# A change to a kernel

A Trainium2 kernel in Tile. Each change is traced through the code before it is run; then its result is given, and at the end why.

## The inputs

From the reference program:

~~~python
D_MODEL = 1024
BATCH = 1
SEQ = 1024
DEPTH = 1
SSD_EXPAND = 2
D_INNER = SSD_EXPAND * D_MODEL
SSD_HEAD_DIM = 64
SSD_HEADS = D_INNER // SSD_HEAD_DIM
SSD_GROUPS = 4
SSD_HEADS_PER_GROUP = SSD_HEADS // SSD_GROUPS
SSD_STATE = 128
SSD_CONV = 4
SSD_CHUNK = 128
SSD_CONV_DIM = D_INNER + 2 * SSD_GROUPS * SSD_STATE
MLA_HEADS = 16
MLA_Q_LORA = 256
MLA_KV_LORA = 128
MLA_NOPE = 64
MLA_ROPE = 32
MLA_QK_DIM = MLA_NOPE + MLA_ROPE
MLA_V_DIM = 64
MLA_WIDTH = MLA_HEADS * MLA_V_DIM
ROPE_THETA = 10000.0
ATTN_Q_BLOCK = 128
D_FF = 2816
FFN_CONV = 3
NORM_EPS = 1e-6
OFF_Z = D_INNER
OFF_XBC = OFF_Z + SSD_CONV_DIM
OFF_DT = OFF_XBC + SSD_HEADS
OFF_QA = OFF_DT + MLA_Q_LORA
OFF_KVA = OFF_QA + MLA_KV_LORA
OFF_KR = OFF_KVA + MLA_ROPE
IN_COLS = OFF_KR + 2 * D_MODEL
kernel_name = "hybrid_ssd_mla_gated_convffn"
~~~

The reference program's inputs, by name, type and shape:

~~~text
x: float32 [1, 1024, 1024]
norm_mix_g: float32 [1, 1024]
w_in: float32 [1, 1024, 7616]
conv_ssd_w: float32 [1, 4, 3072]
conv_ssd_b: float32 [1, 3072]
dt_bias: float32 [1, 32]
a_log: float32 [1, 32]
d_skip: float32 [1, 32]
ssd_norm_g: float32 [1, 2048]
w_ssd_proj: float32 [1, 2048, 1024]
q_a_norm_g: float32 [1, 256]
w_uq: float32 [1, 256, 1536]
kv_a_norm_g: float32 [1, 128]
w_ukv: float32 [1, 128, 2048]
q_norm_g: float32 [1, 96]
k_norm_g: float32 [1, 96]
w_mla_proj: float32 [1, 1024, 1024]
gate_b: float32 [1, 2048]
w_o: float32 [1, 1024, 1024]
norm_ffn_g: float32 [1, 1024]
w_up: float32 [1, 1024, 5632]
conv_ffn_w: float32 [1, 3, 5632]
conv_ffn_b: float32 [1, 5632]
w_down: float32 [1, 2816, 1024]
~~~

## The kernel

This version passes the check below. Parts that the changes do not touch are left out, as marked.

~~~python
from contextlib import ExitStack
import numpy as np
import concourse.bass as bass
import concourse.tile as tile
from concourse import mybir
from concourse._compat import with_exitstack
F32 = mybir.dt.float32
F32R = mybir.dt.float32r
I32 = mybir.dt.int32
AF = mybir.ActivationFunctionType
ALU = mybir.AluOpType
AX = mybir.AxisListType
PSUM = bass.MemoryType.PSUM
P = 128
T = 1024
NT = T // P
D = 1024
KD = D // P
# ... lines 19 to 23 left out
FFT = 22
# ... lines 25 to 52 left out
    "100010000100000010001010010010021110111010310201001100000001011001011101012220000010000000010010"
    "001010010010021120111010510201001101000001021001011001120111100010000100000010001010010010031110"
    "110111100201001100001000011001011101021111200010000010000002000000000001000000000010000001000200"
    "00304203002204204204603630300e0f130b31036033033033039j0300b0b140731035062045053035h0u00d0s280731"
    "03007203406103b10cg29zd102080e"
)
WARM = 16
@with_exitstack
def tile_hybrid_layer(ctx: ExitStack, tc: tile.TileContext, x, cols, cons, w_main, w_small, w_uq, w_ukv,
                      w_ssd, w_mla, w_o, w_up, w_down, out, pace=PACE):
    nc = tc.nc
    V, S, G, PE = nc.vector, nc.scalar, nc.gpsimd, nc.tensor
    const = ctx.enter_context(tc.tile_pool(name="const", bufs=1))
    dram = ctx.enter_context(tc.tile_pool(name="dram", bufs=1, space=bass.MemoryType.DRAM))
    wpool = ctx.enter_context(tc.tile_pool(name="wpool", bufs=2))
    lt = ctx.enter_context(tc.tile_pool(name="lt", bufs=3))
    hp = ctx.enter_context(tc.tile_pool(name="hp", bufs=16))
# ... lines 70 to 75 stand in the diff
    g_d = dram.tile([2 * D, T], F32, name="g_d")
    m_d = dram.tile([D, T], F32, name="m_d")
    x2_d = dram.tile([T, D], F32, name="x2_d")
    cl = const.tile([P, NCOL], F32, name="cl")
    cn = const.tile([P, NCON], F32, name="cn")
    ident = cn[:, CC_ID:CC_ID + 128]
    tri = cn[:, CC_TRI:CC_TRI + 128]
    ones = cn[:, CC_ONE:CC_ONE + 128]
    hgb = const.tile([P, 16], F32, name="hgb")
    hds = const.tile([P, 16], F32, name="hds")
    qg = const.tile([P, 1], F32, name="qg")
    dtt = const.tile([P, NT, HEADS], F32, name="dtt")
    dte = const.tile([P, NT, HEADS], F32, name="dte")
    acum = const.tile([P, NT, HEADS], F32, name="acum")
    cdec = const.tile([P, NT, HEADS], F32, name="cdec")
    def col(c):
        return cl[:, c:c + 1]
    def hs_(half):
        return slice(half * 512, half * 512 + 512)
    def rsqrt_mean(dst, ss, n):
        w = dst.shape[1]
# ... lines 97 to 99 left out
        V.tensor_scalar(dst.bitcast(I32), v.bitcast(I32), 1, None, op0=ALU.logical_shift_right)
        V.tensor_scalar(dst.bitcast(I32), dst.bitcast(I32), -1.0, float(0x5F3759DF), op0=ALU.mult, op1=ALU.add)
        for _ in range(3):
            V.scalar_tensor_tensor(a, dst, -0.5, v, op0=ALU.mult, op1=ALU.mult)
            V.tensor_tensor(a, a, dst, op=ALU.mult)
            V.scalar_tensor_tensor(dst, a, 1.5, dst, op0=ALU.add, op1=ALU.mult)
    def behind(name):
        ins = nc.cur_bb.bb.instructions[-1]
        if name:
            tc.add_manual_dep(ins, name, mybir.DependencyInfo(
                mybir.DependencyClass.NoSync, mybir.DependencyReason.DATA), reason="order")
        return ins.name
    def split(raw, hi, lo, eng=None):
        S.copy(hi, raw)
        (eng or V).tensor_sub(lo, raw, hi.bitcast(F32))
    w_eng = [G]
    def load_split(src, n, hi, lo):
        raw = wpool.tile([P, 512], F32, name="wraw", bufs=2)[:, 0:n]
        nc.sync.dma_start(out=raw, in_=src)
        split(raw, hi, lo, w_eng[0])
# ... lines 120 to 128 left out
    def mm3(ps, a, b, first, last, **more):
        (ah, al), (bh, bl) = a, b
        PE.matmul(ps, lhsT=ah, rhs=bh, start=first, stop=False, **more)
        PE.matmul(ps, lhsT=ah, rhs=bl, start=False, stop=False, **more)
        PE.matmul(ps, lhsT=al, rhs=bh, start=False, stop=last, **more)
    def act_tile():
        return hp.tile([P, 2, 512], F32R, name="h")
    def load_act(src, r0, s):
        raw = lt.tile([P, 512], F32, name="lt")
        nc.sync.dma_start(out=raw, in_=src[r0:r0 + P, s])
        t = act_tile()
        split(raw, t[:, 0, :], t[:, 1, :])
# ... lines 141 to 148 left out
    def drain(gens):
        for g in gens:
            for _ in g:
# ... lines 152 to 154 left out
    def advance(n):
        while n > 0 and background:
            r = next(background[0], None)
            if r is None:
                background.pop(0)
# ... lines 160 to 163 left out
    def fill():
        i = places[0]
        places[0] += 1
        advance(int(pace[i], 36) if i < len(pace) else 0)
    def flush(left=0):
        while len(background) > left:
            for _ in background[0]:
                assert _
            background.pop(0)
    def norm(tiles, outs, pool, ss=None, junk=None, group=1, alternate=None):
        for i0 in range(0, 4, group):
# ... lines 175 to 185 left out
            V.tensor_scalar(v, st[:, 0, :], 1.0 / D, EPS, op0=ALU.mult, op1=ALU.add)
# ... lines 187 to 189 left out
            for _ in range(3):
# ... lines 191 to 200 left out
    def transposed(tiles, k, gcol, psp, name="tps"):
        ps = psp.tile([P, 512], F32, name=name)
        for i in range(4):
            PE.transpose(ps[:, i * P:(i + 1) * P], tiles[i][:, k * P:(k + 1) * P], ident)
        t = act_tile()
        S.activation(t[:, 0, :], ps, AF.Copy, scale=col(gcol + k))
        V.scalar_tensor_tensor(t[:, 1, :], ps, col(gcol + k), t[:, 0, :].bitcast(F32),
                               op0=ALU.mult, op1=ALU.subtract)
        return t
    mctx = ctx.enter_context(ExitStack())
    mp = mctx.enter_context(tc.tile_pool(name="mp", bufs=1))
    qah = mp.tile([P, 2, T], F32R, name="qah")
    qal = mp.tile([P, 2, T], F32R, name="qal")
    kvh = mp.tile([P, T], F32R, name="kvh")
    kvl = mp.tile([P, T], F32R, name="kvl")
    krr = mp.tile([P, NT, 32], F32, name="krr")
    krs = mp.tile([P, NT], F32, name="krs")
# ... lines 218 to 228 stand in the diff
        w = gate0[0] if ct == 0 else load_w(w_main[40 + ct], [P, KD, P])
        for half in range(2):
            while len(h[half]) < KD:
                yield False
            ps = lin_tile()
            yield from steps([w], h[half], ps, range(KD), KD)
            gt = lt.tile([P, 512], F32, name="lt")
            S.activation(gt, ps, AF.Tanh, bias=hgb[:, ct:ct + 1], scale=0.5)
            nc.sync.dma_start(out=g_d[ct * P:(ct + 1) * P, hs_(half)], in_=gt)
    pend = []
    def later():
        while pend:
            pend.pop(0)()
    def z_tiles(*cts):
        ws = [load_w(w_main[ct], [P, KD, P]) for ct in cts]
        for half in range(2):
            for w, ct in zip(ws, cts):
# ... lines 246 to 252 stand in the diff
                V.scalar_tensor_tensor(zt, zt, 1.0, ps, op0=ALU.add, op1=ALU.mult)
                later()
                nc.sync.dma_start(out=z_d[ct * P:(ct + 1) * P, hs_(half)], in_=zt)
    background += [gate_tile(c) for c in range(16)] + [z_tiles(c) for c in range(11)]
    bctx = ExitStack()
    bp = bctx.enter_context(tc.tile_pool(name="bp", bufs=1))
    bps = bctx.enter_context(tc.tile_pool(name="bps", bufs=2, space=PSUM))
    with tc.tile_pool(name="ap", bufs=2) as apool, tc.tile_pool(name="bls", bufs=4, space=PSUM) as bls:
        sm = bp.tile([P, NT, 448], F32, name="sm")
        sq = sm.rearrange("p a b -> p (a b)")
        sq = [sq[:, 1536:2560], sq[:, 2560:3584]]
        xs = [apool.tile([P, D], F32, name="xt", bufs=8) for _ in range(NT)]
        ws = [(bp.tile([P, 2, 448], F32R, name="shi", bufs=4), bp.tile([P, 2, 448], F32R, name="slo", bufs=4))
              for _ in range(4)]
        for t in range(4):
            (nc.sync if t % 2 == 0 else nc.scalar).dma_start(out=xs[t], in_=x[t * P:(t + 1) * P, :])
        nc.sync.dma_start(out=cl[:, 0:CG_CONVW], in_=cols[:, 0:CG_CONVW])
        nc.sync.dma_start(out=cn, in_=cons[:, 0:NCON])
        raws = []
        def small_load(k):
            raws.append(apool.tile([P, 448], F32, name="wsraw", bufs=3) if k % 5 > 1 else
# ... lines 274 to 280 left out
        def small_split(k):
            hi, lo = ws[k // 2]
            S.copy(hi[:, k % 2, :], raws[k])
            G.tensor_sub(lo[:, k % 2, :], raws[k], hi[:, k % 2, :].bitcast(F32))
# ... lines 285 to 293 left out
        for _ in range(WARM):
            PE.transpose(bps.tile([P, 512], F32, name="tps")[:, 0:P], ident, ident)
        n0, n1 = [norm(xs[i:i + 4], xs[i:i + 4], apool, junk=sq, group=4) for i in (0, 4)]
        for _ in range(4):
# ... lines 298 to 300 left out
        for half in range(2):
            tiles = xs[4 * half:4 * half + 4]
            banks = [bls.tile([P, 512], F32, name="bl") for _ in range(4)]
            for k in range(KD):
                if half:
                    fill()
                h[half].append(transposed(tiles, k, CG_MIX, bps))
                if not half:
                    for _ in range(1 if 1 < k < 6 else 2):
# ... lines 310 to 312 left out
                    else:
                        gate0.append(load_w(w_main[40], [P, KD, P]))
                if k:
                    if half:
                        fill()
                    small(half, k - 1, banks)
            if half:
                fill()
            small(half, KD - 1, banks)
            if not half:
                drain([n1])
                fill()
            for i in range(4):
                t = 4 * half + i
                S.copy(sm[:, t, :], banks[i][:, :448])
                junk = bp.tile([P, 384], F32, name="ljunk", bufs=1)
                S.activation(junk[:, 0:256], sm[:, t, 32:288], AF.Square, accum_out=ss[:, 0, t:t + 1])
                S.activation(junk[:, 256:384], sm[:, t, 288:416], AF.Square, accum_out=ss[:, 1, t:t + 1])
            if not half:
                G.tensor_scalar(hgb, cl[:, CG_GATEB:CG_GATEB + 16], 0.5, None, op0=ALU.mult)
                G.tensor_scalar(hds, cl[:, CG_DSKIP:CG_DSKIP + 16], 0.5, None, op0=ALU.mult)
                G.tensor_scalar(qg, col(CG_QG), QSCALE, None, op0=ALU.mult)
# ... lines 335 to 338 left out
    for half in range(2):
        ts_ = slice(4 * half, 4 * half + 4)
        V.tensor_tensor(sm[:, ts_, 32:288], sm[:, ts_, 32:288],
                        rr[:, 0, ts_].unsqueeze(2).broadcast_to([P, 4, 256]), op=ALU.mult)
        V.tensor_tensor(sm[:, ts_, 288:416], sm[:, ts_, 288:416],
                        rr[:, 1, ts_].unsqueeze(2).broadcast_to([P, 4, 128]), op=ALU.mult)
    for half in range(2):
        for b in range(3):
            fill()
            ps = bps.tile([P, 512], F32, name="tps")
            for i in range(4):
                PE.transpose(ps[:, i * P:(i + 1) * P], sm[:, half * 4 + i, 32 + b * P:32 + (b + 1) * P], ident)
            s = hs_(half)
# ... lines 352 to 361 left out
    for tab, c0 in ((rq, CG_QR), (rk, CG_KR)):
        g1 = cl[:, c0:c0 + 16].unsqueeze(1).broadcast_to([P, NT, 16])
        g2 = cl[:, c0 + 16:c0 + 32].unsqueeze(1).broadcast_to([P, NT, 16])
        G.tensor_tensor(tab[:, 0], cos, g1, op=ALU.mult)
        G.tensor_tensor(tab[:, 1], sin, g2, op=ALU.mult)
        G.tensor_tensor(tab[:, 2], sin, g1, op=ALU.mult)
        G.tensor_tensor(tab[:, 3], cos, g2, op=ALU.mult)
    kr = sm[:, :, 416:448]
    sq = bq.tile([P, NT, 32], F32, name="krsq")
    V.tensor_tensor(sq, kr, kr, op=ALU.mult)
    V.tensor_reduce(krs, sq, axis=AX.X, op=ALU.add)
    tmp = bq.tile([P, NT, 16], F32, name="krtmp")
    G.tensor_tensor(krr[:, :, 0:16], kr[:, :, 0:16], rk[:, 0], op=ALU.mult)
    G.tensor_tensor(tmp, kr[:, :, 16:32], rk[:, 1], op=ALU.mult)
    G.tensor_tensor(krr[:, :, 0:16], krr[:, :, 0:16], tmp, op=ALU.subtract)
    G.tensor_tensor(krr[:, :, 16:32], kr[:, :, 0:16], rk[:, 2], op=ALU.mult)
    G.tensor_tensor(tmp, kr[:, :, 16:32], rk[:, 3], op=ALU.mult)
    G.tensor_tensor(krr[:, :, 16:32], krr[:, :, 16:32], tmp, op=ALU.add)
# ... lines 380 to 382 left out
    V.tensor_tensor(v, sm[:, :, 0:32], cl[:, CG_DTB:CG_DTB + 32].unsqueeze(1).broadcast_to([P, NT, 32]),
                    op=ALU.add)
    V.tensor_scalar(e, v, -1.0, None, op0=ALU.mult)
    V.tensor_tensor(e, e, v, op=ALU.min)
    S.activation(e, e, AF.Exp)
    V.tensor_scalar(u, e, 2.0, None, op0=ALU.add)
    V.reciprocal(u, u)
    V.tensor_tensor(e, e, u, op=ALU.mult)
    V.tensor_tensor(u, e, e, op=ALU.mult)
# ... lines 392 to 394 left out
    V.scalar_tensor_tensor(dtt, dtt, 1.0, e, op0=ALU.add, op1=ALU.mult)
    V.tensor_scalar(v, v, 0.0, None, op0=ALU.max)
    V.scalar_tensor_tensor(dtt, dtt, 2.0, v, op0=ALU.mult, op1=ALU.add)
    ea = bq.tile([P, HEADS], F32, name="ea")
    S.activation(ea, cl[:, CG_ALOG:CG_ALOG + 32], AF.Exp)
    V.scalar_tensor_tensor(v, dtt, -1.0, ea.unsqueeze(1).broadcast_to([P, NT, 32]), op0=ALU.mult, op1=ALU.mult)
    va = v.rearrange("p t h -> p (t h)")
    fill()
    ps = bps.tile([P, 512], F32, name="tps")
    PE.matmul(ps[:, 0:256], lhsT=tri, rhs=va, start=True, stop=True)
    S.copy(acum.rearrange("p t h -> p (t h)"), ps[:, 0:256])
# ... lines 406 to 408 left out
    S.copy(tot, ps[:, 0:256])
# ... lines 410 to 412 left out
    V.tensor_scalar(dtt, dtt, 0.5, None, op0=ALU.mult)
    V.scalar_tensor_tensor(dte.rearrange("p t h -> p (t h)"), tot, 0.25, dtt.rearrange("p t h -> p (t h)"),
                           op0=ALU.mult, op1=ALU.mult)
    act_ = bq.tile([HEADS, T], F32, name="act_")
    for half in range(2):
        fill()
# ... lines 419 to 421 left out
        S.copy(act_[:, hs_(half)], ps[0:32, :])
    nc.sync.dma_start(out=ac_d, in_=act_)
    bctx.close()
    with tc.tile_pool(name="cp", bufs=2) as cp, tc.tile_pool(name="pss", bufs=4, space=PSUM) as pss, \
            tc.tile_pool(name="psv", bufs=2, space=PSUM) as psv:
        negw = cp.tile([P, 512], F32, name="negw", bufs=1)
        nc.sync.dma_start(out=negw, in_=cons[:, NCON + 256:NCON + 768])
        negt = cp.tile([P, P], F32, name="negt", bufs=1)
        V.tensor_scalar(negt, tri, -NEG, NEG, op0=ALU.mult, op1=ALU.add)
        nid = cp.tile([P, P], F32R, name="nid", bufs=1)
        V.tensor_scalar(nid, ident, -1.0, None, op0=ALU.mult)
        mcol = [cp.tile([P, 100], F32R, name=f"mc{hd}", bufs=1) for hd in range(2)]
# ... lines 434 to 437 left out
        def qkv_steps(pr):
            lo = cp.tile([P, 640], F32R, name="wql", bufs=1)
            hi = cp.tile([P, 640], F32R, name="wqh", bufs=1)
            load_split(w_uq[pr].rearrange("p k n -> p (k n)"), 384, hi[:, 0:384], lo[:, 0:384])
            load_split(w_ukv[pr], 256, hi[:, 384:640], lo[:, 384:640])
            vt = cp.tile([P, NT, 128], F32, name="vt")
            halves = []
            qkv[pr] = (halves, vt)
            for half in range(2):
                qk = cp.tile([P, 4, 4, 97], F32, name="qk")
                G.memset(qk[:, :, 0:2, 96:97], 0.0)
                G.memset(qk[:, :, 2:4, 96:97], 1.0)
                halves.append(qk)
                ss = cp.tile([P, 4, 4], F32, name="qss")
                for t in range(4):
# ... lines 453 to 458 left out
                    S.copy(qk[:, t, 0:2, 0:96], ps[:, 0:192].rearrange("p (h d) -> p h d", d=96))
                    V.tensor_copy(qk[:, t, 2:4, 0:64], ps[:, 192:320].rearrange("p (h d) -> p h d", d=64))
                    S.copy(vt[:, 4 * half + t, :], ps[:, 320:448])
                    if t % 2:
                        t2 = slice(t - 1, t + 1)
                        sqt = cp.tile([P, 512], F32, name="sqt", bufs=1)
# ... lines 465 to 472 left out
                V.tensor_tensor(ss[:, :, 2:4], ss[:, :, 2:4], krs[:, th].unsqueeze(2).broadcast_to([P, 4, 2]),
                                op=ALU.add)
                rr = cp.tile([P, 4, 4], F32, name="qrr")
                rsqrt_mean(rr.rearrange("p t h -> p (t h)"), ss.rearrange("p t h -> p (t h)"), 96)
                for hd in range(2):
                    G.tensor_tensor(qk[:, :, 2 + hd, 64:96], krr[:, th],
                                    rr[:, :, 2 + hd:3 + hd].broadcast_to([P, 4, 32]), op=ALU.mult)
                    V.tensor_tensor(qk[:, :, hd, 0:96], qk[:, :, hd, 0:96],
                                    rr[:, :, hd:hd + 1].broadcast_to([P, 4, 96]), op=ALU.mult)
                    V.tensor_tensor(qk[:, :, 2 + hd, 0:64], qk[:, :, 2 + hd, 0:64],
                                    rr[:, :, 2 + hd:3 + hd].broadcast_to([P, 4, 64]), op=ALU.mult)
                    x1 = qk[:, :, hd, 64:80]
                    x2 = qk[:, :, hd, 80:96]
                    ra = cp.tile([P, 4, 16], F32, name="ra")
                    rb = cp.tile([P, 4, 16], F32, name="rb")
                    G.tensor_tensor(ra, x1, rq[:, 2, th], op=ALU.mult)
                    G.tensor_tensor(rb, x2, rq[:, 1, th], op=ALU.mult)
                    G.tensor_tensor(x1, x1, rq[:, 0, th], op=ALU.mult)
                    G.tensor_tensor(x1, x1, rb, op=ALU.subtract)
                    G.tensor_tensor(x2, x2, rq[:, 3, th], op=ALU.mult)
                    G.tensor_tensor(x2, x2, ra, op=ALU.add)
# ... lines 494 to 496 left out
        def qk_transposed(pr, half, hd, kind):
            qk = qkv[pr][0][half]
# ... lines 499 to 502 left out
            th = cp.tile([97, 512], F32R, name=f"{kind}h{half}")
            tl = cp.tile([97, 512], F32R, name=f"{kind}l{half}")
            S.activation(th, ps[0:97], AF.Copy, scale=g)
            V.scalar_tensor_tensor(tl, ps[0:97], g, th.bitcast(F32), op0=ALU.mult, op1=ALU.subtract)
            qkvT[pr, half, hd, kind] = (th, tl)
        def maxima(pr, half, hd):
            qh = qkvT[pr, half, hd, "q"][0]
            nm = cp.tile([P, 2, 4], F32, name="nm")
            for i in range(4):
                n = (i + 1) * P
                for j in range(half + 1):
                    kh = qkvT[pr, j, hd, "k"][0]
# ... lines 515 to 533 left out
            S.copy(qh[96:97, :], ps[96:97, :])
            yield
        def key_block(pr, half, j, hd, accs):
            c0 = max(0, j - 4 * half) * P
            w = 512 - c0
            qh, ql = qkvT[pr, half, hd, "q"]
            kh, kl = qkvT[pr, j // 4, hd, "k"]
            ks = slice((j % 4) * P, (j % 4 + 1) * P)
            ps = bank()
            mm3(ps[:, 0:w], (kh[:, ks], kl[:, ks]), (qh[:, c0:512], ql[:, c0:512]), True, True)
            if j >= 4 * half:
                V.tensor_tensor(ps[:, 0:P], ps[:, 0:P], negt, op=ALU.add)
            e = cp.tile([P, 512], F32, name="e", bufs=6)
            S.activation(e[:, c0:512], ps[:, 0:w], AF.Exp)
            if j == 0:
                accs.append(cp.tile([P, 512], F32, name="acc"))
                S.copy(accs[hd], e)
            else:
                (V if hd else G).tensor_tensor(accs[hd][:, c0:512], accs[hd][:, c0:512], e[:, c0:512], op=ALU.add)
            return e
        def values(pr, j, es, c0, pv, first, last):
            vt = qkv[pr][1]
            for hd in range(2):
# ... lines 557 to 569 stand in the diff
                a = half * 512 + (c % 2) * 256
                nc.sync.dma_start(out=l_d[2 * pr + c // 2, a:a + 256], in_=lr[32 * c:32 * c + 1, 0:256])
        def chain(*gens):
            for g in gens:
                yield from g
        def transposes(pr, half):
            for kind in ("k", "q"):
                for hd in range(2):
                    qk_transposed(pr, half, hd, kind)
                    yield
        def both(pr, half):
            a, b = maxima(pr, half, 0), maxima(pr, half, 1)
            for _ in range(5):
                for g in (a, b):
                    next(g, None)
                    yield
        SIDE = [[1, 1, 1, 1, 1, 1, 1, 1, 2, 2, 2, 2], [1] * 10 + [0] * 1 + [2] * 7 + [0] * 6]
        def attention():
            for g, n in ((qkv_steps(0), 10), (transposes(0, 0), 4), (both(0, 0), 10)):
                for _ in range(n):
# ... lines 590 to 602 stand in the diff
                        side = chain(transposes(pr, 1), both(pr, 1))
                    elif pr + 1 < npair:
                        side = chain(qkv_steps(pr + 1), transposes(pr + 1, 0), both(pr + 1, 0))
                    else:
                        side = iter(())
                    todo = iter(SIDE[half])
                    def aside():
                        for _ in range(next(todo)):
                            fill()
                            next(side, None)
                    pv = psv.tile([P, 512], F32, name="pv")
                    accs = []
                    for j in range(4 * half + 4):
                        es = []
                        for hd in range(2):
                            fill()
# ... lines 619 to 633 stand in the diff
    ya0 = [None] * 16
    head = []
    with tc.tile_pool(name="dp", bufs=2) as dp, tc.tile_pool(name="psx", bufs=1, space=PSUM) as psx, \
            tc.tile_pool(name="psy", bufs=1, space=PSUM) as psy:
        chan = {}
        finished = [0]
        abcs, zts = [], []
        craws = [dp.tile([P, T + 3], F32, name="craw") for _ in range(2)]
        for raw in craws:
            G.memset(raw[:, 0:3], 0.0)
        turn = [0]
        def abc_load(n):
            if n < GROUPS * NT:
                g, c = divmod(n, NT)
                t = dp.tile([P, 8, P], F32, name="abc", bufs=3)
                nc.scalar.dma_start(out=t, in_=ac_d[8 * g:8 * g + 8, c * P:(c + 1) * P].partition_broadcast(P))
                abcs.append(t)
        def z_load(n):
            if n < GROUPS * NT:
                g, c = divmod(n, NT)
                t = dp.tile([P, 4, P], F32, name="zt")
                nc.scalar.dma_start(out=t, in_=z_d[4 * g * P:4 * (g + 1) * P, c * P:(c + 1) * P]
                                    .rearrange("(j p) t -> p j t", p=P))
                zts.append(t)
        def conv_tile(ct, c):
            w = load_w(w_main[16 + ct], [P, KD, P])
            raw = craws[turn[0] % 2]
            turn[0] += 1
            cw = CG_CONVW + 4 * ct
            for half in range(2):
                ps = lin_tile()
                yield from steps([w], h[half], ps, range(KD), KD)
                S.copy(raw[:, 3 + half * 512:3 + half * 512 + 512], ps)
                later()
            S.activation(c, raw[:, 3:T + 3], AF.Identity, bias=col(CG_CONVB + ct), scale=col(cw + 3))
            for k in range(3):
                V.scalar_tensor_tensor(c, raw[:, k:k + T], col(cw + k), c, op0=ALU.mult, op1=ALU.add)
            def silu():
                th = raw[:, 3:T + 3]
                S.activation(th, c, AF.Tanh, scale=0.5)
                V.scalar_tensor_tensor(c, th, 1.0, c, op0=ALU.add, op1=ALU.mult)
            pend.append(silu)
        def conv_group(g):
            for n in (16, 20):
                chan[n + g] = dp.tile([P, T], F32, name="chan", bufs=4)
                yield from conv_tile(n + g, chan[n + g])
            while finished[0] < g - 1:
                yield False
            chan[g] = dp.tile([P, 4, T], F32, name="xg")
            for j in range(4):
                yield from conv_tile(4 * g + j, chan[g][:, j, :])
        def ssd_inputs(g, c):
            Bt, Ct, xs = chan[16 + g], chan[20 + g], chan[g]
            cs = slice(c * P, (c + 1) * P)
            hs = slice(8 * g, 8 * g + 8)
            abc_load(g * NT + c + 1)
            abc = abcs.pop(0)
            xp = psx.tile([P, 512], F32, name="xp")
            for j in range(4):
                PE.transpose(xp[:, j * P:(j + 1) * P], xs[:, j, cs], ident)
            sp = psx.tile([P, 512], F32, name="sp")
            PE.matmul(sp[:, 0:P], lhsT=Bt[:, cs], rhs=Ct[:, cs], start=True, stop=True)
            if c < NT - 1:
                PE.transpose(sp[:, 256:384], Bt[:, cs], ident)
            sm = dp.tile([P, P], F32, name="sm_")
            V.scalar_tensor_tensor(sm, sp[:, 0:P], 0.25, tri, op0=ALU.mult, op1=ALU.mult)
            seg = dp.tile([P, 8, P], F32, name="seg")
            for hd in range(8):
# ... lines 702 to 708 stand in the diff
                            dtt[:, c, hs].unsqueeze(2).broadcast_to([P, 8, 64]), op=ALU.mult)
            xde = bt = None
            if c < NT - 1:
                xde = dp.tile([P, 512], F32, name="xde")
                V.tensor_tensor(xde.rearrange("p (h d) -> p h d", d=64), xv,
# ... lines 714 to 719 stand in the diff
            return abc, seg, xdt, xde, bt
        def ssd_state(g, c, inp, st):
            hs = slice(8 * g, 8 * g + 8)
            _, _, _, xde, bt = inp
            sn = psx.tile([P, 512], F32, name="sn")
            PE.matmul(sn, lhsT=bt, rhs=xde, start=True, stop=True)
            nst = dp.tile([P, 512], F32, name="st")
            if c == 0:
                S.copy(nst, sn)
            else:
                G.tensor_tensor(nst.rearrange("p (h d) -> p h d", d=64), st.rearrange("p (h d) -> p h d", d=64),
                                cdec[:, c, hs].unsqueeze(2).broadcast_to([P, 8, 64]), op=ALU.mult)
                V.tensor_tensor(nst, nst, sn, op=ALU.add)
            return nst
        def ssd_output(g, c, inp, st):
            abc, seg, xdt, _, _ = inp
            cs = slice(c * P, (c + 1) * P)
            yp = psy.tile([P, 512], F32, name="yp", bufs=2)
            for j in range(4):
                for e in range(2):
                    hd = 2 * j + e
                    PE.matmul(yp[64 * e:64 * e + 64, j * P:(j + 1) * P], lhsT=xdt[:, hd * 64:(hd + 1) * 64],
                              rhs=seg[:, hd, :], start=True, stop=c == 0)
                if c > 0:
                    for e in range(2):
                        hd = 2 * j + e
                        PE.matmul(yp[64 * e:64 * e + 64, j * P:(j + 1) * P], lhsT=st[:, hd * 64:(hd + 1) * 64],
                                  rhs=abc[:, hd, :], start=False, stop=True)
            x = chan[g]
            z_load(g * NT + c + 1)
            for j in range(4):
                V.scalar_tensor_tensor(x[:, j, cs], x[:, j, cs], hds[:, 4 * g + j:4 * g + j + 1],
# ... lines 752 to 766 stand in the diff
            yield
            for c in range(NT):
                inp = nxt
                nst = None
                if c < NT - 1:
                    nst = ssd_state(g, c, inp, st)
                    if c:
                        ssd_squares(g, c - 1)
                    yield
                    nxt = ssd_inputs(g, c + 1)
                    yield
                else:
                    ssd_squares(g, c - 1)
                ssd_output(g, c, inp, st)
                st = nst
                yield
        def ssd_finish(g, half):
            x, s = chan[g], hs_(half)
# ... lines 785 to 791 left out
            rr = dp.tile([P, 4], F32, name="grr")
            rsqrt_mean(rr, np_[:, 0:4], 512)
            yield
            yield
            np_ = psy.tile([P, 512], F32, name="np_")
            for i in range(4):
                PE.matmul(np_[:, i * P:(i + 1) * P], lhsT=rr[:, i:i + 1].broadcast_to([P, P]), rhs=ident,
                          start=True, stop=True)
            for j in range(4):
                V.scalar_tensor_tensor(x[:, j, s], x[:, j, s], col(CG_SSDG + 4 * g + j), np_,
                                       op0=ALU.mult, op1=ALU.mult)
                r0 = (4 * g + j) * P
                if g == GROUPS - 1 and half == 0:
                    t = act_tile()
                    split(x[:, j, s], t[:, 0, :], t[:, 1, :])
                    ya0[4 * g + j] = t
                else:
                    nc.sync.dma_start(out=y_d[r0:r0 + P, s], in_=x[:, j, s])
# ... lines 810 to 833 stand in the diff
                s = hs_(half)
                n = turn[0] = turn[0] + 1
                gt = dp.tile([P, 512], F32, name="rb", bufs=3) if n % 5 < 3 else \
                    dp.tile([P, T], F32, name="chan", bufs=4)[:, 0:512]
                nc.sync.dma_start(out=gt, in_=g_d[(8 + ct) * P:(9 + ct) * P, s])
# ... lines 839 to 845 stand in the diff
            for ct in range(4):
                yield from one(load_w(w_mla[ct], [P, KD, P]), ct, 0)
            for ct in range(4, 8):
                w = load_w(w_mla[ct], [P, KD, P])
                for half in range(2):
                    yield from one(w, ct, half)
            for ct in range(4):
                yield from one(load_w(w_mla[ct], [P, KD, P]), ct, 1)
                ya0[ct] = load_act(y_d, ct * P, hs_(0))
        def first_ssd_tile():
            ws = [load_w(w_ssd[0, kp], [P, KD, P]) for kp in range(2)]
            ps = lin_tile()
            head.append(ps)
            for k in range(4, 12):
                ya0[k] = load_act(y_d, k * P, hs_(0))
            order = [0, 1, 2, 3, 12, 13, 14, 15, 4, 5, 6, 7, 8, 9, 10, 11]
            for n, k in enumerate(order):
                while ya0[k] is None:
# ... lines 864 to 868 left out
        ls = dp.tile([P, P], F32, name="bt")
        lv = l_d.rearrange("h (c t) -> (h c) t", t=P)
        for n, _ in enumerate(conv_group(0)):
            if n == 17:
                nc.sync.dma_start(out=ls, in_=lv)
            if n == 33:
                name = [ins for ins in nc.cur_bb.bb.instructions if ins.engine == mybir.EngineType.DVE][-1].name
                V.reciprocal(ls, ls)
                behind(name)
                nc.sync.dma_start(out=lv, in_=ls)
        later()
        z_load(0)
        background.append(z_tiles(11))
        fins = []
        for g in range(GROUPS):
            if g + 1 < GROUPS:
                background += [conv_group(g + 1), z_tiles(*((12,), (13,), (14, 15))[g])]
            else:
                background += [mla_tiles()]
            advance(8 if g else 14)
            n = (106, 104, 128, 112)[g]
            for u, _ in enumerate(ssd_steps(g)):
# ... lines 891 to 898 stand in the diff
            if g + 1 < GROUPS:
                flush(1 if g < 2 else 0)
                later()
        w_eng[0] = V
        background.append(first_ssd_tile())
        while fins:
            advance(4)
            if next(fins[0], 0) == 0:
                fins.pop(0)
        flush()
    uctx = ExitStack()
    psd = uctx.enter_context(tc.tile_pool(name="psd", bufs=6, space=PSUM))
    upctx = uctx.enter_context(ExitStack())
    up = upctx.enter_context(tc.tile_pool(name="up", bufs=1))
    tpctx = ExitStack()
    flat = "p a b -> p (a b)"
# ... lines 915 to 927 left out
    def w_split(raw, hl, eng):
        hi, lo = [t[:, 0:raw.shape[1], :].rearrange(flat) for t in hl]
        r = raw.rearrange(flat)
        S.copy(hi, r)
        eng.tensor_sub(lo, r, hi.bitcast(F32))
        return hl
    def w_first(q):
        q.a = w_split(q.r1, w_tiles(0), G)
    def w_sums(q, t=None):
        q.s = t or up.tile([P, KD, P], F32, name="us", bufs=1)
        G.tensor_tensor(q.s[:, 0:4, :], q.r2[:, 0:4, :], q.r2[:, 4:8, :], op=ALU.add)
        G.tensor_tensor(q.s[:, 4:8, :], q.s[:, 0:4, :], q.r1[:, 0:4, :], op=ALU.subtract)
        G.tensor_tensor(q.r2[:, 0:4, :], q.r1[:, 0:4, :], q.r2[:, 0:4, :], op=ALU.subtract)
        G.tensor_tensor(q.r1[:, 4:8, :], q.r1[:, 4:8, :], q.s[:, 4:8, :], op=ALU.subtract)
    def w_second(q, eng=None):
        q.b = w_split(q.s, w_tiles(1), eng or G)
# ... lines 944 to 950 left out
    with tc.tile_pool(name="ep", bufs=2) as ep:
        x2b = []
        with tc.tile_pool(name="em", bufs=2) as em:
# ... lines 954 to 966 left out
            def quarter(name, i, v, t, eng):
                hi, lo = [t[:, n, :].rearrange("p (i c) -> p i c", c=P) for n in range(2)]
                S.copy(hi, v)
                eng.tensor_sub(lo, v, hi.bitcast(F32))
                BQ[name][i] = t
            pairs = [Pair() for _ in range(3)]
# ... lines 973 to 975 left out
            def hp_tiles():
                return [act_tile().rearrange("p a (b c) -> p (a b) c", c=P) for _ in range(2)]
            for half in range(2):
                if half:
                    w_raw(q0)
                    w_raw(q1)
                s = hs_(half)
                ya = ya0 if half == 0 else [load_act(y_d, k * P, s) for k in range(16)]
                ms = []
                for ct in range(8):
                    gt = em.tile([P, 512], F32, name="gt")
                    nc.scalar.dma_start(out=gt, in_=g_d[ct * P:(ct + 1) * P, s])
                    mt = em.tile([P, 512], F32, name="mt")
                    nc.scalar.dma_start(out=mt, in_=m_d[ct * P:(ct + 1) * P, s])
                    if half == 0 and ct == 0:
                        ps = head[0]
                    else:
                        ps = lin_tile()
# ... lines 994 to 1000 stand in the diff
                if half:
                    x0 = [x2b[0][:, i, :] for i in range(4)]
                    drain([norm(x0, x0, ep, x2ss[0])])
                big = ep.tile([P, 4, D], F32, name="x2")
                x2b.append(big)
                for i in range(4):
                    r0 = (half * 4 + i) * P
                    nc.sync.dma_start(out=big[:, i, :], in_=x[r0:r0 + P, :])
                sq4 = ep.tile([P, 4, 4], F32, name="sq4")
                x2ss.append(sq4)
                nq = 0
                for cq in range(4):
                    banks = [bank6() for _ in range(4)]
                    qs = slice(cq * 256, (cq + 1) * 256)
                    for kp in range(2):
                        wh, wl = load_w(w_o[cq, kp], [P, 4, 256])
# ... lines 1017 to 1026 left out
                        for i in range(4):
# ... lines 1028 to 1033 left out
                            if kp:
                                V.tensor_tensor(big[:, i, qs], ps, big[:, i, qs], op=ALU.add)
                                junk = em.tile([P, 256], F32, name="junk", bufs=1)
# ... lines 1037 to 1039 left out
                            if half and i % 2 and nq < KD:
                                quarter("11" if nq < 4 else "21", nq % 4, h2_raw(nq, 0), act_tile(), G)
# ... lines 1042 to 1045 left out
        tp = tpctx.enter_context(tc.tile_pool(name="tp", bufs=12, side="right"))
        a_d = dram.tile([FFT * P, T], F32, name="a_d")
        def product(ps, hl, c0, name, first, last):
            hi, lo = hl
            for i in range(4):
                b = BQ[name][i]
                mm3(ps, (hi[:, c0 + i, :], lo[:, c0 + i, :]), (b[:, 0, :], b[:, 1, :]), first and i == 0, last and i == 3,
# ... lines 1053 to 1059 left out
        def gate_row(q):
            q.ug = up.tile([P, T + 2], F32, name="ug", bufs=2)
            G.memset(q.ug[:, 0:2], 0.0)
        def c11(q):
            s1 = lt.tile([P, 512], F32, name="lt")
            S.copy(s1, q.x)
# ... lines 1066 to 1069 left out
        def p6(q, sums=True):
            drain([product(q.x, q.b, 4, "t2", False, True)])
            q.s2 = lt.tile([P, 512], F32, name="lt")
            S.copy(q.s2, q.x)
            if sums:
                both_sums(q)
        def both_sums(q):
            q.q = lt.tile([P, 512], F32, name="lt")
# ... lines 1078 to 1081 left out
        def value_row(q):
            q.uv = ux[0].tile([P, T + 2], F32, name="uv", bufs=2)
            G.memset(q.uv[:, 0:2], 0.0)
# ... lines 1085 to 1087 left out
        def conv(q, kind, u):
            c = ux[0].tile([P, T], F32, name=f"uc{kind}", bufs=2 - kind)
            ct = kind * FFT + q.j
            cw = CG_FW + 3 * ct
            S.activation(c, u[:, 2:T + 2], AF.Identity, bias=col(CG_FB + ct), scale=col(cw + 2))
            for k in range(2):
                V.scalar_tensor_tensor(c, u[:, k:k + T], col(cw + k), c, op0=ALU.mult, op1=ALU.add)
# ... lines 1095 to 1113 left out
        S.copy(bh.rearrange(flat), q1.s.rearrange(flat))
# ... lines 1115 to 1123 left out
        def low(left=0):
            while len(late) > left:
                lo, v, hi, name, i, t = late.pop(0)
                V.tensor_sub(lo, v, hi.bitcast(F32))
                BQ[name][i] = t
        def job(name, i, v, t, minuend=None, subtrahend=None):
# ... lines 1130 to 1132 left out
            S.copy(hi, v)
            late.append((lo, v, hi, name, i, t))
# ... lines 1135 to 1177 left out
        V.tensor_tensor(q0.q, q0.y, q0.q, op=ALU.add)
# ... lines 1179 to 1182 left out
        V.tensor_tensor(q1.q, q1.y, q1.q, op=ALU.add)
# ... lines 1184 to 1193 left out
    for q in (q0, q1):
        value_row(q)
        S.copy(q.uv[:, 514:1026], q.q)
# ... lines 1197 to 1205 left out
    first = []
    def first_acts(k):
        raw = up.tile([P, KD, P], F32, name=f"ur{1 + k % 2}", bufs=2).rearrange(rows)
        nc.sync.dma_start(out=raw, in_=a_d[k * P:(k + 1) * P, :])
        first.append([tp.tile([P, 2, 512], F32R, name="tq").rearrange(rows) for _ in range(2)])
        split(raw, *first[k])
# ... lines 1212 to 1255 left out
    with tc.tile_pool(name="fp", bufs=6) as fp:
        for ch in range(2):
            banks = [bank6() if t < 6 else lin_tile() for t in range(NT)]
            xrs = []
            for kp in range(FFT // 2):
                wh, wl = load_w(w_down[ch, kp], [P, 2, 512])
                if kp == FFT // 2 - 2:
                    for t in range(NT):
                        xrs.append(fp.tile([P, 512], F32, name="xr", bufs=8))
                        nc.sync.dma_start(out=xrs[t], in_=x2_d[t * P:(t + 1) * P, ch * 512:(ch + 1) * 512])
                pair = []
                for k in range(2 * kp, 2 * kp + 2):
                    if ch == 0 and k < 4:
                        pair.append(first[k])
                        continue
                    ar = fp.tile([P, T], F32, name="ar")
                    nc.sync.dma_start(out=ar, in_=a_d[k * P:(k + 1) * P, :])
                    hi = hp.tile([P, T], F32R, name="h")
                    lo = hp.tile([P, T], F32R, name="h")
                    split(ar, hi, lo)
                    pair.append((hi, lo))
                last = kp == FFT // 2 - 1
                order = [(k, t) for t in range(NT) for k in range(2)] if last else \
                    [(k, t) for k in range(2) for t in range(NT)]
                for k, t in order:
                    hi, lo = pair[k]
                    tk = slice(t * P, (t + 1) * P)
                    mm3(banks[t], (hi[:, tk], lo[:, tk]), (wh[:, k, :], wl[:, k, :]), kp == 0 and k == 0, last and k == 1)
                    if last and k == 1:
# ... lines 1285 to 1299 left out
def _cols(v):
    return v.reshape(-1, P).T
def _layout(inputs):
# ... lines 1303 to 1310 left out
    def row(v):
        return np.broadcast_to(v[None, :], (P, v.shape[0]))
# ... lines 1313 to 1331 left out
    ang = np.arange(T, dtype=f)[:, None] * inv[None, :].astype(f)
    r["cons"] = np.ascontiguousarray(np.concatenate([
        np.eye(P, dtype=f),
# ... lines 1335 to 1353 left out
def kernel(**inputs):
# ... lines 1355 to 1358 left out
    for name, v in _layout(inputs).items():
        arrays[f"in_{name}"] = v
        args.append(nc.dram_tensor(f"in_{name}", v.shape, F32, kind="ExternalInput").ap())
    o = nc.dram_tensor("out_0", (T, D), F32, kind="ExternalOutput").ap()
# ... lines 1363 to 1365 left out
    return r.results[0]["out_0"].reshape(1, T, D)
~~~

## The check

Each version is built for the chip and then run in the instruction-level simulator with its race detector on. The run must end, and the outputs must be finite and agree with the reference within bounds. A version can fail by a data race, a semaphore race, a deadlock, NaN or inf, wrong values, a read of memory that it has not written, or a refusal by the build. The simulator fills memory that was never written with NaN and refuses most reads of bytes that still belong to an earlier tile. Tile gives a tile its slot at its first write; tiles of one tag take their slots in the order in which the code first writes them, while other ready work may be reordered; a deadlock over slots is found when the kernel is built. The race detector takes semaphore waits and drains, with what follows from them, as order. Queue order serves between TensorE's matmuls and transposes, except in the row-tile case below; on another engine it does not order a compute instruction's write after an earlier compute instruction's read, whatever the distance. It also counts as data races, when nothing orders them, two engines on one PSUM bank and 32-partition quadrant, reads included; two matmuls from different row tiles of one tiling mode into one bank and quadrant; and two Pool instructions in which different Q7 cores both read or both write the same 16 partitions, the cores being counted from each operand's start partition. A wait on an engine's compute instruction covers its earlier compute instructions. Most reads of SBUF or PSUM bytes last written under another tensor's name are refused, padding included.

## Change 1, to the kernel above

~~~diff
--- before.py
+++ after.py
@@ -70,6 +70,7 @@
     pl = ctx.enter_context(tc.tile_pool(name="pl", bufs=2, space=PSUM))
     ac_d = dram.tile([HEADS, T], F32, name="ac_d")
     at_d = dram.tile([D, T], F32, name="at_d")
+    as_d = dram.tile([D, 2, T], F32R, name="as_d")
     l_d = dram.tile([MH, T], F32, name="l_d")
     y_d = dram.tile([2 * D, T], F32, name="y_d")
     z_d = dram.tile([2 * D, T], F32, name="z_d")
@@ -218,11 +219,9 @@
     rq = mp.tile([P, 4, NT, 16], F32, name="rq")
     h = [[], []]
     at = []
-    def load_at(k, s, pool, name):
-        raw = pool.tile([P, 512], F32, name=name, bufs=3)
-        nc.sync.dma_start(out=raw, in_=at_d[k * P:(k + 1) * P, s])
+    def load_at(k, s):
         t = act_tile()
-        split(raw, t[:, 0, :], t[:, 1, :])
+        nc.sync.dma_start(out=t, in_=as_d[k * P:(k + 1) * P, :, s])
         return t
     gate0 = []
     def gate_tile(ct):
@@ -246,7 +245,7 @@
                 ps = lin_tile()
                 for k, _ in enumerate(steps([w], h[half], ps, range(KD), KD)):
                     if half and cts[-1] == 15 and k % 2 == 0:
-                        at.append(load_at(len(at), hs_(0), dp, "rb"))
+                        at.append(load_at(len(at), hs_(0)))
                     yield True
                 zt = lt.tile([P, 512], F32, name="lt")
                 S.activation(zt, ps, AF.Tanh, scale=0.5)
@@ -557,13 +556,13 @@
                 PE.matmul(pv[hd * 64:(hd + 1) * 64, c0:512], lhsT=vt[:, j, hd * 64:(hd + 1) * 64],
                           rhs=es[hd][:, c0:512], start=first, stop=last)
         def output(pr, half, accs, pv):
-            ao = cp.tile([P, 512], F32, name="ao", bufs=1)
-            S.copy(ao, pv)
-            nc.sync.dma_start(out=at_d[pr * P:(pr + 1) * P, hs_(half)], in_=ao)
             ps = bank()
             for c in range(4):
                 PE.matmul(ps[32 * c:32 * c + 32, 0:256], lhsT=ones[:, 0:32],
                           rhs=accs[c // 2][:, (c % 2) * 256:(c % 2) * 256 + 256], start=True, stop=True)
+            ao = cp.tile([P, 512], F32, name="ao", bufs=1)
+            S.copy(ao, pv)
+            nc.sync.dma_start(out=at_d[pr * P:(pr + 1) * P, hs_(half)], in_=ao)
             lr = cp.tile([P, 512], F32, name="e", bufs=6)
             S.copy(lr[0:97, 0:256], ps[0:97, 0:256])
             for c in range(4):
@@ -590,13 +589,16 @@
                     fill()
                     next(g, None)
             queue = []
-            def value_step():
-                pr, half, j, es, pv, accs = queue.pop(0)
-                last = j == 4 * half + 3
-                values(pr, j, es, max(0, j - 4 * half) * P, pv, j == 0, last)
+            def value_steps():
+                done = [queue.pop(0) for _ in range(2)]
+                last = done[1][2] == 4 * done[1][1] + 3
                 if last:
                     fill()
+                for pr, half, j, es, pv, accs in done:
+                    values(pr, j, es, max(0, j - 4 * half) * P, pv, j == 0, j == 4 * half + 3)
+                if last:
                     output(pr, half, accs, pv)
+            units = 0
             for pr in range(npair):
                 for half in range(2):
                     if half == 0:
@@ -619,15 +621,17 @@
                             es.append(key_block(pr, half, j, hd, accs))
                             aside()
                         queue.append((pr, half, j, es, pv, accs))
+                        units += 1
+                        if units > 2:
+                            fill()
                         if len(queue) > 2:
-                            fill()
-                            value_step()
+                            value_steps()
                         aside()
                     for _ in side:
                         fill()
-            while queue:
-                fill()
-                value_step()
+            fill()
+            fill()
+            value_steps()
         attention()
         flush()
     mctx.close()
@@ -702,7 +706,6 @@
                 S.activation(seg[:, hd, :], abc[:, hd, :], AF.Relu, bias=acum[:, c, 8 * g + hd:8 * g + hd + 1],
                              scale=-1.0)
             S.activation(seg, seg, AF.Exp, scale=-1.0)
-            V.tensor_tensor(seg, seg, sm.unsqueeze(1).broadcast_to([P, 8, P]), op=ALU.mult)
             xv = xp.rearrange("p (h d) -> p h d", d=64)
             xdt = dp.tile([P, 512], F32, name="xdt")
             V.tensor_tensor(xdt.rearrange("p (h d) -> p h d", d=64), xv,
@@ -714,6 +717,7 @@
                                 dte[:, c, hs].unsqueeze(2).broadcast_to([P, 8, 64]), op=ALU.mult)
                 bt = dp.tile([P, P], F32, name="bt")
                 V.tensor_copy(bt, sp[:, 256:384])
+            V.tensor_tensor(seg, seg, sm.unsqueeze(1).broadcast_to([P, 8, P]), op=ALU.mult)
             if c > 0:
                 S.activation(abc, abc, AF.Exp)
                 V.tensor_tensor(abc, abc, Ct[:, cs].unsqueeze(1).broadcast_to([P, 8, P]), op=ALU.mult)
@@ -752,15 +756,16 @@
                                        yp[:, j * P:(j + 1) * P], op0=ALU.mult, op1=ALU.add)
             V.scalar_tensor_tensor(x[:, :, cs], zts.pop(0), 0.5, x[:, :, cs], op0=ALU.mult, op1=ALU.mult)
         sums = {}
-        squared = [None]
+        squared = [None, None]
         def ssd_squares(g, c):
             if c % 4 == 0:
                 sums[g, c // 4] = dp.tile([P, 512], F32, name="sqs")
             sq = dp.tile([P, 4, P], F32, name="sq_", bufs=1)
             S.activation(sq, chan[g][:, :, c * P:(c + 1) * P], AF.Square)
+            squared[0] = behind(None)
             G.tensor_tensor(sq[:, 0:2, :], sq[:, 0:2, :], sq[:, 2:4, :], op=ALU.add)
             G.tensor_tensor(sums[g, c // 4][:, (c % 4) * P:(c % 4 + 1) * P], sq[:, 0, :], sq[:, 1, :], op=ALU.add)
-            squared[0] = behind(None)
+            squared[1] = behind(None)
         def ssd_steps(g):
             st = None
             nxt = ssd_inputs(g, 0)
@@ -810,24 +815,36 @@
             if half:
                 finished[0] = g + 1
             yield
-        loaded, stores = [], []
-        def normalize(n):
-            if stores:
-                nc.sync.dma_start(out=stores[0][0], in_=stores[0][1])
-                stores.pop()
-            if loaded:
-                raw, rb, dst = loaded.pop()
+        normed = {}
+        def normalize(v):
+            def parts(first):
+                n, r = divmod(v - first, 4)
+                return normed.get(n) if r == 0 else None
+            if parts(7):
+                raw, rb, dst = normed.pop((v - 7) // 4)
+                nc.sync.dma_start(out=dst[:, 1, :], in_=raw.bitcast(F32R))
+            if parts(6):
+                raw, rb, dst = parts(6)
+                nc.sync.dma_start(out=dst[:, 0, :], in_=rb.bitcast(F32R))
+                G.tensor_sub(raw.bitcast(F32R), raw, rb)
+                behind(squared[1])
+            if parts(5):
+                raw, rb, dst = parts(5)
+                S.copy(rb.bitcast(F32R), raw)
+                behind(squared[0])
+            if parts(4):
+                raw, rb, dst = parts(4)
                 G.tensor_tensor(raw, raw, rb, op=ALU.mult)
-                behind(squared[0])
-                stores.append((dst, raw))
-            if n < 16:
-                k, s = n // 2, hs_(n % 2)
+                behind(squared[1])
+            n, r = divmod(v - 1, 4)
+            if r == 0 and n < 16:
+                k, s = n % 8, hs_(n // 8)
                 raw = dp.tile([P, 512], F32, name="rb", bufs=3)
                 rb = dp.tile([P, 512], F32, name="nb")
                 nc.sync.dma_start(out=raw, in_=at_d[k * P:(k + 1) * P, s])
                 for hd in range(2):
                     nc.sync.dma_start(out=rb[64 * hd:64 * hd + 64, :], in_=l_d[2 * k + hd, s].partition_broadcast(64))
-                loaded.append((raw, rb, at_d[k * P:(k + 1) * P, s]))
+                normed[n] = raw, rb, as_d[k * P:(k + 1) * P, :, s]
         def mla_tiles():
             at1 = []
             def one(w, ct, half):
@@ -839,7 +856,7 @@
                 ps = lin_tile()
                 for k, _ in enumerate(steps([w], (at, at1)[half], ps, range(KD), KD)):
                     if len(at1) < 8 and k % 4 == 0:
-                        at1.append(load_at(len(at1), hs_(1), lt, "lt"))
+                        at1.append(load_at(len(at1), hs_(1)))
                     yield True
                 V.scalar_tensor_tensor(gt, gt, 1.0, ps, op0=ALU.add, op1=ALU.mult)
                 nc.sync.dma_start(out=m_d[ct * P:(ct + 1) * P, s], in_=gt)
@@ -891,8 +908,7 @@
                 advance((u + 1) * n // 23 - u * n // 23)
                 if (u % 2 or u == 0) and fins and next(fins[0], 0) == 0:
                     fins.pop(0)
-                if u % 3 == 1 and (g < 2 or g == 2 and u < 5):
-                    normalize(8 * g + u // 3)
+                normalize(23 * g + u)
                 if u == 14:
                     fins.append(ssd_finish(g, 0))
             fins.append(ssd_finish(g, 1))
@@ -994,7 +1010,8 @@
                         drain([steps([load_w(w_ssd[ct, kp], [P, KD, P]) for kp in range(2)], ya, ps, range(16), 16)])
                     V.scalar_tensor_tensor(gt, gt, 1.0, ps, op0=ALU.add, op1=ALU.mult)
                     V.tensor_tensor(gt, gt, mt, op=ALU.add)
-                    m = em.tile([P, 2, 512], F32R, name="m", bufs=8)
+                    m = em.tile([P, 2, 512], F32R, name="ma", bufs=3) if ct < 3 else \
+                        em.tile([P, 2, 512], F32R, name="m", bufs=5)
                     S.mul(m[:, 0, :], gt, 0.5)
                     V.scalar_tensor_tensor(m[:, 1, :], gt, 0.5, m[:, 0, :].bitcast(F32), op0=ALU.mult, op1=ALU.subtract)
                     ms.append(m)
~~~

### Trace

1. The diff, in order.
- A DRAM tile `as_d` [D, 2, T] in F32R is added.
- `load_at` loses its F32 staging tile and `split`, and DMAs straight from `as_d` into an F32R `act_tile`. Its callers drop their pool and tag (`rb`, `lt`).
- `output` runs the four sum matmuls before the `ao` copy.
- `value_step` becomes `value_steps`, which pops two queue entries; `units` counts the fills.
- The `seg` by `sm` multiply moves after the `bt` copy.
- `squared` becomes two names, one on ScalarE and one on Pool.
- `normalize` becomes a staged pipeline over v, using tags `rb` and `nb` and storing both halves to `as_d`.
- It is called on every unit with `23 * g + u`.
- The `m` tiles split into `ma` (3) and `m` (5).

2. `value_steps` pairing. A half has 4 or 8 values of j. After j0 the queue is 1, after j1 it is 2, and after j2 it is 3, so j0 and j1 are popped and j2 stays. After j3 it is 2. At the next half's j0 it is 3, and j2 and j3 are popped. Both entries always come from one half, since each half is even, so `last` and the loop variables passed to `output` name the right half. After the final half two entries remain and the closing call takes both. Every `pv` gets its start at j == 0 and its stop at 4 * half + 3.

3. Could slots deadlock there? Tag `e` has 6 slots. At the new j0, four old tiles (j2, j3) and two new ones are live, which is six. `lr` comes seventh, after the value matmuls in the code; those matmuls read old `es` that are already written, so a slot frees. Tag `acc` has the pool's 2 slots. The new half's `S.copy(accs[hd], e)` is traced ahead of the old `output`, so it needs the old accumulators released. The releasing sum matmuls read only old `accs` and take a bank; the new key banks are freed by their Exps, which do not need the new accumulator. The sums do not read `ao`, so that release comes without the `ao` copy. No cycle shows in the printed lines.

4. `fill` count. The old code filled once per unit from the third on, once before each output, and twice at the end. The new code has `units > 2`, the same output fill, and two final fills. The totals match.

5. The `seg` move. The readers of `seg` are in `ssd_output`, after `ssd_inputs` returns; `sm` and `seg` are both still held. `xdt`, `xde` and `bt` do not read `seg`. Closed.

6. Trips of `normalize`. Printed yields of `ssd_steps` give one at the start, three for each of seven c, and one for the last: 23, so u runs 0..22 and v runs 0..91. At v = 1, n = 0 loads. v = 4 multiplies, v = 5 copies the high part into `rb` and loads n = 1, v = 6 stores the high part and subtracts, v = 7 stores the low part and pops. Negative quotients such as v = 3 look up key -1 and get None. The last, n = 15, loads at v = 61 and finishes at v = 67. Two entries at most are live, within `nb`'s two and `rb`'s three slots. `gt` shares `rb` only in `mla_tiles`, appended at g = 3 (v = 69).

7. Are `as_d`'s bytes written before they are read? With `k, s = n % 8, hs_(n // 8)`, half 0 is n = 0..7 and ends at v = 35. `z_tiles(14, 15)` is appended at g = 2, from v = 46, and reads half 0. Half 1 ends at v = 67, before `mla_tiles` reads it. Every row, both planes and both halves are written under that name first.

8. `behind` edges. `squared[0]` names the Square on ScalarE and is used after `S.copy`; `squared[1]` names the Pool add and is used after Pool instructions. Each names an instruction traced earlier, or None, which adds nothing. No cycle follows.

9. `ma` and `m` hold 3 + 5 = 8 tiles of 4 KiB, the former `m` total, and ct < 3 fills `ma` exactly once per half.

10. Operands of the new DMAs. The lines are `nc.sync.dma_start(out=dst[:, 0, :], in_=rb.bitcast(F32R))`, the same for `raw`, and `nc.sync.dma_start(out=t, in_=as_d[k * P:(k + 1) * P, :, s])`. Shapes agree: [128, 512] and [128, 2, 512]. Is the dtype legal on that queue? Source and destination are both named F32R, so at sight nothing is converted. The Trainium skill's DMA page says otherwise: a float32r source is read as float32, so a float32r destination always casts; a cast during DMA belongs to SWDGE, issued from GpSimd, and the split is enforced when the kernel is built. These DMAs are issued from `nc.sync`, which is HWDGE. The bitcast of the source does not help, because the destination remains F32R.

11. Does any printed DMA of the earlier version land in F32R? `load_split`, `load_act`, the old `load_at` and the `ar` loads all land in F32 tiles and then `split`; their F32R tiles are written by ScalarE, VectorE or Pool. So no printed line shows a sync DMA into F32R being accepted. The new stores are reached unconditionally at v = 6 for n = 0, in g = 0, while the kernel is traced.

12. Weighing. The pairing, slots, counts and the order of `as_d` hold by the printed lines. The one fault is the cast on the sync queue, certain on every schedule and met before any simulation. The forecast is a refusal by the build at the first DMA into `as_d`; the remaining doubt is whether the builder applies the cast rule when both sides are named F32R.

Verdict before the run: the build refuses it (chance of passing: 24 in 100).

### Result

The version was refused by the build.

~~~text
ValueError: only gpsimd can initiate dmas that cast (dtypes that differ, or float32r to float32r), but attempted to cast in_=AP(tensor=Tile(name='nb_8256', shape=VecI64([128, 512]), dtype=dt.float32r, base_partition=0, manual_sbuf_range=None, manual_base_name=None, donated_from=None), offset=0, ap=[[512, 128], [1, 512]], const_val=None, runtime_checks=(), dep_tracking_offset=None) to out=AP(tensor=Tile(name='as_d_74', shape=VecI64([1024, 2, 1024]), dtype=dt.float32r, base_partition=0, manual_sbuf_range=None, manual_base_name=None, donated_from=None), offset=0, ap=[[2048, 128], [1, 512]], const_val=None, runtime_checks=(), dep_tracking_offset=None)
  line 1381, in kernel: tile_hybrid_layer(tc, *args, o)
  line 911, in tile_hybrid_layer: normalize(23 * g + u)
  line 828, in normalize: nc.sync.dma_start(out=dst[:, 0, :], in_=rb.bitcast(F32R))
~~~

## Trying a fix

Step 10 found this fault. The message names its first store, from `nb_8256` to `as_d_74`, both float32r, issued by `nc.sync` in `normalize`. The `raw` store and the `load_at` load have the same slip. The stores can move plain F32 bytes; the load must be issued from GpSimd.

~~~diff
--- before.py
+++ after.py
@@ -71,5 +71,5 @@
     ac_d = dram.tile([HEADS, T], F32, name="ac_d")
     at_d = dram.tile([D, T], F32, name="at_d")
-    as_d = dram.tile([D, 2, T], F32R, name="as_d")
+    as_d = dram.tile([D, 2, T], F32, name="as_d")
     l_d = dram.tile([MH, T], F32, name="l_d")
     y_d = dram.tile([2 * D, T], F32, name="y_d")
@@ -222,5 +222,5 @@
     def load_at(k, s):
         t = act_tile()
-        nc.sync.dma_start(out=t, in_=as_d[k * P:(k + 1) * P, :, s])
+        nc.gpsimd.dma_start(out=t, in_=as_d[k * P:(k + 1) * P, :, s])
         return t
     gate0 = []
@@ -823,8 +823,8 @@
             if parts(7):
                 raw, rb, dst = normed.pop((v - 7) // 4)
-                nc.sync.dma_start(out=dst[:, 1, :], in_=raw.bitcast(F32R))
+                nc.sync.dma_start(out=dst[:, 1, :], in_=raw)
             if parts(6):
                 raw, rb, dst = parts(6)
-                nc.sync.dma_start(out=dst[:, 0, :], in_=rb.bitcast(F32R))
+                nc.sync.dma_start(out=dst[:, 0, :], in_=rb)
                 G.tensor_sub(raw.bitcast(F32R), raw, rb)
                 behind(squared[1])
~~~

The stores become F32 to F32, and the one remaining cast, F32 to F32R in `load_at`, is on the queue that may cast. Both planes are already rounded by the ScalarE copy and the Pool subtraction, so the values should survive. The new risk is GpSimd DMA itself, which no printed line used before: its descriptor space and its place among the Pool instructions. A second fault in slots or in the pairing could also have been hidden by the early refusal. Chance of passing: 69 in 100.

The patched version passed the check.

The run confirms that no cast on the sync queue remains and that the GpSimd load passes build and simulator; the patched version was not run on a chip. The patch cures the fault and keeps the staged split. It gives up the load's place on the sync queue. "the load must be issued from GpSimd" holds while its destination stays float32r; viewing that destination as F32 is another place to mend, which no run tested.

## Why change 1 failed

By the build's rule, only GpSimd may initiate a DMA that casts, and float32r to float32r counts as one. The Trainium skill's DMA page gives the reason: a float32r source is read as float32, so a float32r destination always casts. Before the change, `load_at` was protected because its DMA landed in an F32 tile and `split` wrote the F32R planes on the engines.

On a chip. The build refuses this version, so no program exists and nothing reaches a chip.

On a chip. The build refuses this version, so no program exists and nothing reaches a chip.

The trace in hindsight. The forecast was right. Step 10 decided it by applying the float32r rule to the sync DMAs, and step 11 placed the first one reached. Step 6 holds on the live entries: entry n is popped at v = 4n + 7, and entry n + 2 loads only at v = 4n + 9. The doubt in step 12, whether the cast rule applies when both sides are F32R, is settled by the message. Step 1 misnames one thing: `units` counts the queued values of j and lets a fill through from the third on, as step 4 has it; it does not count the fills. Step 3's finding of no slot cycle rested on the printed lines; the patched version, which keeps that code, built and passed.

To carry over. When a change gives a DMA a source and a destination whose dtypes differ, or both of which are float32r, the DMA casts and must be issued from GpSimd. Viewing the source as float32r does not avoid that while the destination is float32r; a store to DRAM that need not convert can name both sides as float32, as the patched stores do.
